# A change to a kernel

A Trainium2 kernel in Tile for eight cores. Each change is traced through the code before it is run; then its result is given, and at the end why.

## The inputs

From the reference program:

~~~python
D_MODEL = 1024
BATCH = 1
SEQ = 2048
DEPTH = 1
MIX_WIDTH = D_MODEL
ATT_WIDTH = MIX_WIDTH // 2
POOL_WIDTH = MIX_WIDTH - ATT_WIDTH
HEAD_DIM = 64
N_Q_HEADS = ATT_WIDTH // HEAD_DIM
N_KV_HEADS = 2
Q_PER_KV = N_Q_HEADS // N_KV_HEADS
KV_WIDTH = N_KV_HEADS * HEAD_DIM
Q_BLOCK = 128
GRID_W = 64
AXIS_ROPE_DIM = HEAD_DIM // 2
ROPE_THETA = 10000.0
POOL_WINDOWS = (2, 4, 8, 16)
N_POOL_GROUPS = len(POOL_WINDOWS)
POOL_GROUP_DIM = POOL_WIDTH // N_POOL_GROUPS
IN_PROJ_WIDTH = ATT_WIDTH + 2 * KV_WIDTH + POOL_WIDTH
D_FF = 2816
CONV_W = 3
N_MOD = 6
EPS = 1e-6
kernel_name = "hybrid_gqa_pool_convffn_adaln_block"
_drawn_inputs = setup_float32
def setup_float32(seed: int = 0) -> dict:
    key = jax.random.key(0)
    ks = jax.random.split(key, 16)
    f32 = jnp.float32
    nrm = lambda k, shape, s: jax.random.normal(k, shape, f32) * s
    return {
        "x": nrm(ks[0], (BATCH, SEQ, D_MODEL), 1.0),
        "c": nrm(ks[1], (BATCH, D_MODEL), 1.0),
        "w_ada": nrm(ks[2], (DEPTH, D_MODEL, N_MOD * D_MODEL), 0.5 * D_MODEL ** -0.5),
        "b_ada": nrm(ks[3], (DEPTH, N_MOD * D_MODEL), 0.01),
        "norm1_g": 1.0 + nrm(ks[4], (DEPTH, D_MODEL), 0.02),
        "w_in": nrm(ks[5], (DEPTH, D_MODEL, IN_PROJ_WIDTH), D_MODEL ** -0.5),
        "q_norm_g": 1.0 + nrm(ks[6], (DEPTH, HEAD_DIM), 0.02),
        "k_norm_g": 1.0 + nrm(ks[7], (DEPTH, HEAD_DIM), 0.02),
        "w_pool": nrm(ks[8], (DEPTH, N_POOL_GROUPS, POOL_GROUP_DIM, POOL_GROUP_DIM), POOL_GROUP_DIM ** -0.5),
        "pool_scale": 1.0 + nrm(ks[9], (DEPTH, POOL_WIDTH), 0.1),
        "w_out": nrm(ks[10], (DEPTH, MIX_WIDTH, D_MODEL), MIX_WIDTH ** -0.5),
        "norm2_g": 1.0 + nrm(ks[11], (DEPTH, D_MODEL), 0.02),
        "w_up": nrm(ks[12], (DEPTH, D_MODEL, 2 * D_FF), D_MODEL ** -0.5),
        "conv_w": nrm(ks[13], (DEPTH, CONV_W, 2 * D_FF), CONV_W ** -0.5),
        "conv_b": nrm(ks[14], (DEPTH, 2 * D_FF), 0.01),
        "w_down": nrm(ks[15], (DEPTH, D_FF, D_MODEL), D_FF ** -0.5),
    }
def setup_float32(seed=0):
    import zlib
    import numpy as np
    out = dict(_drawn_inputs(seed))
    spreads = {}
    factors = {'b_ada': 5.252,
     'norm1_g': 8.0,
     'q_norm_g': 8.0,
     'k_norm_g': 8.0,
     'pool_scale': 2.97,
     'norm2_g': 8.0,
     'conv_b': 34.441}
    for name, (base, spread) in spreads.items():
        noise = np.random.default_rng([zlib.crc32(name.encode()), seed]).standard_normal(out[name].shape)
        drawn = base * np.exp(spread * noise) if base else spread * noise
        out[name] = __import__('jax').numpy.asarray(drawn.astype(out[name].dtype))
    for name, factor in factors.items():
        out[name] = (out[name] * factor).astype(out[name].dtype)
    return out
def setup_inputs():
    return {k: jnp.asarray(v).astype(jnp.bfloat16) for k, v in setup_float32(0).items()}
~~~

## The kernel

This version passes the check below. Parts that the changes do not touch are left out, as marked.

~~~python
import numpy as np
import concourse.bass as bass
from concourse import mybir
from concourse.libnrt import PhysicalAddress, get_dma_mask_from_physical, logical_to_physical_core_id
F32 = mybir.dt.float32
BF = mybir.dt.bfloat16
FH = mybir.dt.float16
ACT = mybir.ActivationFunctionType
ALU = mybir.AluOpType
AX = mybir.AxisListType
NC = 8
T = 2048
D = 1024
TL = T // NC
KC = D // 128
DFF = 2816
MF = DFF // 128
EPS = 1e-6
GRP = [list(range(NC))]
WINS = (2, 4, 8, 16)
MA = 16
WARM = 17
MSC = 128.0
MSC2 = float(np.array([MSC, MSC], np.float16).view(np.float32)[0])
def input_shard_spec():
    sh = ("core_a", "core_b", "hbm")
    return {"c": (None, sh), "w_ada": (None, sh, None)}
ORDER = list(range(0, 64)) + list(range(192, 256)) + list(range(64, 192))
# ... lines 29 to 57 left out
def kernel(tc, ins, outs):
# ... lines 59 to 65 left out
    def after(inst, prev):
        tc.add_manual_dep(inst.ins, prev.ins.name, sync_dep, reason="order of loads")
        return inst
    with (
        tc.sbuf_pool(name="c", bufs=1) as cp,
        tc.sbuf_pool(name="xw", bufs=1, reuse_waits="tile") as xp,
        tc.sbuf_pool(name="uw", bufs=1, reuse_waits="tile") as up_,
    ):
# ... lines 74 to 76 left out
        pp_cm = tc.psum_pool(name="ps", bufs=1, reuse_waits="tile")
# ... lines 78 to 80 left out
        def banks(first, n=1, names="ps"):
            turn = [0]
            def tile(name=names, dt=F32):
                turn[0] += 1
                b = first[(turn[0] - 1) % len(first)]
                return pp.tile([128, n * (512 if dt == F32 else 1024)], dt, name=name, offset=b * 2048)
            return tile
        psA, psB, psV, psT = banks((0, 2), 2), banks((4, 5)), banks((6,)), banks((7,))
        turns = [7, 4, 5]
        def psR(name, dt=F32, hold=False):
            b = turns.pop(0)
            if not hold:
                turns.append(b)
            t = pp.tile([128, 512 if dt == F32 else 1024], dt, name=name, offset=b * 2048)
            return (t, b) if hold else t
        psL = banks((1, 3))
        psX, psP = banks((0, 2)), banks((1, 3, 4, 5))
        psU = banks((0, 2, 6, 7, 1, 3, 4, 5))
        mk = ep.tile([128, TL], FH, name="mk")
        mva = ep.tile([128, 2, 2, 65], BF, name="mva")
        KA = xp.tile([128, NC, 2, TL], FH, name="KA", offset=32768)
        VA = ep.tile([128, NC, 260], BF, name="VA")
        qA = [ep.tile([128, 4, 2, 128], FH, name=f"qA{t}") for t in range(2)]
        zt = [ep.tile([128, 128], FH, name=f"z{i}") for i in range(2)]
        hx = cp.tile([128, 10, 16], BF, name="hx")
        mhalf = cp.tile([128, 8], F32, name="mhalf")
        ut = [up_.tile([128, 512], FH, name=f"ut{i}", offset=53504 + i * 1024) for i in range(3)]
        bandh = up_.tile([128, 4, 128], FH, name="bandh", offset=61440)
        def constants():
            nc.vector.memset(ut[2][:], 0.0)
            nc.vector.memset(bandh[:], 0.0)
            nc.vector.memset(mhalf[:], -0.5)
            nc.vector.memset(mva[:], 1.0)
            for t in range(2):
                nc.vector.memset(qA[t][64:128, :, 0, :], 0.0)
                nc.vector.memset(qA[t][0:64, :, 1, :], 0.0)
                nc.vector.memset(zt[t][:], 0.0)
                nc.vector.memset(hx[:, 9 * t, :], 0.0)
        ORDERED = {mybir.EngineType.PE, mybir.EngineType.Activation, mybir.EngineType.DVE, mybir.EngineType.Pool}
# ... lines 120 to 122 left out
        one = cp.tile([128, 1], F32, name="one")
        nc.vector.memset(one[:], 1.0)
        warm = cp.tile([128, 1], F32, name="warm")
        nc.scalar.activation(warm[:], one[:], ACT.Exp)
        constants()
        c_sb = cp.tile([128, 1], BF, name="c_sb")
        nc.sync.dma_start(out=c_sb[:], in_=ins["c"][:, :].rearrange("o p -> p o"))
        wa = xp.tile([128, 6 * D], BF, name="wa", offset=0)
        nc.sync.dma_start(out=wa[:, 0 : 2 * D], in_=ins["w_ada"][0, :, 0 : 2 * D])
        xt = [cp.tile([128, D], BF, name=f"xt{i}") for i in range(2)]
        xh = cp.tile([16, D], BF, name="xh")
        tab = cp.tile([128, 384], F32, name="tab")
# ... lines 135 to 145 left out
        r1 = cp.tile([68, 128], BF, name="r1")
        r2 = cp.tile([128, 128], BF, name="r2")
        r3 = cp.tile([48, 128], BF, name="r3")
        gqk = cp.tile([128, 2, 64], BF, name="gqk")
# ... lines 150 to 157 left out
        wi = xp.tile([128, KC, 1280], BF, name="wi", offset=12288)
        wiv = ins["w_in"][0].rearrange("(k p) n -> p k n", p=128)
        ce = cp.tile([128, 1], F32, name="ce")
        nc.scalar.activation(ce[:], c_sb[:], ACT.Exp, scale=-1.0)
        nc.vector.tensor_scalar(ce[:], ce[:], 1e38, 1.0, ALU.min, ALU.add)
        cr = cp.tile([128, 1], F32, name="cr")
        nc.vector.reciprocal(cr[:], ce[:])
        ca = cp.tile([128, 1], FH, name="ca")
        nc.vector.tensor_mul(ca[:], c_sb[:], cr[:])
        mods = cp.tile([128, 48], F32, name="mods")
        ptl = cp.tile([128, 48], F32, name="ptl")
        pta = [cp.tile([128, NC, 16], F32, name="pta0"), cp.tile([128, NC, 32], F32, name="pta1")]
        def ada_mm(i):
            lo, hi = ((0, 16), (16, 48))[i]
            ps = psV("ada")
            for t in range(lo, hi):
                nc.tensor.matmul(ps[:, t : t + 1], lhsT=wa[:, t * 128 : (t + 1) * 128], rhs=ca[:], start=True, stop=True)
            return nc.scalar.copy(ptl[:, lo:hi], ps[:, lo:hi])
        def ada_ag(i):
            lo, hi = ((0, 16), (16, 48))[i]
            cm = tc.collective(replica_groups=GRP, shared_outs=[pta[i][:]], sems=1)
            cc = cm.__enter__()
            inc = cc.remote_dma_broadcast_einops(pta[i][:], ptl[:, lo:hi], remote_sem=cc.sems[0], repeat="R p f -> S p R f")
            trig = cc.last_trigger
            cc.wait_inc(cc.sems[0], inc, acquire=[pta[i][:]])
            return cm, trig
        def ada_sum(i):
            lo, hi = ((0, 16), (16, 48))[i]
            nc.vector.tensor_reduce(mods[:, lo:hi], pta[i][:].rearrange("p r t -> p t r"), AX.X, ALU.add)
            nc.vector.tensor_add(mods[:, lo:hi], mods[:, lo:hi], cols[:, lo:hi])
        cols = cp.tile([128, 68], F32, name="cols")
        cwc = cp.tile([128, 176], F32, name="cwc")
        first = ada_mm(0)
        cc_cm, trig = ada_ag(0)
        for o in (512, 0, 256):
            after(nc.sync.dma_start(out=wi[:, :, o : o + 256], in_=wiv[:, :, o : o + 256]), first if o == 512 else trig)
        after(nc.sync.dma_start(out=wa[:, 2 * D : 6 * D], in_=ins["w_ada"][0, :, 2 * D : 6 * D]), trig)
        nc.vector.memset(KA[64:128, :, 0, :].bitcast(F32), MSC2)
        nc.vector.memset(KA[0:64, :, 1, :].bitcast(F32), MSC2)
        idh = cp.tile([128, 128], FH, name="idh")
        nc.vector.tensor_copy(idh[:], idf)
        idb = cp.tile([128, 128], BF, name="idb")
        nc.vector.tensor_copy(idb[:], idf)
        sel = cp.tile([8, 8, 128], FH, name="sel")
# ... lines 202 to 204 left out
        band = up_.tile([128, 2, 4, TL], FH, name="band", offset=57344)
        wpl = cp.tile([128, 4, 128], BF, name="wpl")
        n1, n2 = cols[:, 48:56], cols[:, 56:64]
        psc, cvb = cols[:, 64:68], cwc[:, 132:176]
        a1 = cp.tile([128, 8], F32, name="a1")
        b1 = mods[:, 0:8]
        if True:
            def rstd_of(ms, name, w=1, parts=128):
                r = ep.tile([128, w], F32, name=name)
                nc.vector.tensor_scalar(r[0:parts], ms, EPS, None, ALU.add)
                nc.gpsimd.tensor_tensor(r[0:parts], r[0:parts], mhalf[0:parts, 0:w], ALU.pow)
                return r
            hT = up_.tile([128, KC, 272], FH, name="hT", offset=49152)
            psx = [psB(f"xT{i}", FH)[:].rearrange("p (k c) -> p k c", k=4) for i in range(2)]
            def norm1(i, xx, p):
                ms = ep.tile([128, 1], F32, name=f"ms{i}")
                sq = ep.tile([128, D], BF, name="sq", bufs=1, tag="sq")
                nc.scalar.activation(sq[0:p], xx[0:p, :], ACT.Square, scale=1.0 / 32, accum_out=ms[0:p])
                return ms
            def norm1_T(i, xx, p, r, out_of):
                xn = ep.tile([128, D], FH, name="xn", bufs=2 if i < 2 else 1, tag="xn" if i < 2 else "xnh")
                nc.vector.tensor_scalar(xn[0:p], xx[0:p, :], r[0:p], None, ALU.mult)
                for k in range(KC):
                    nc.tensor.transpose(out_of(k), xn[0:p, k * 128 : (k + 1) * 128], idh[0:p, 0:p])
                return xn
            wps = psA("warm")
            for i in range(2):
                r = rstd_of(norm1(i, xt[i], 128)[:], f"n1_{i}")
                xn = norm1_T(i, xt[i], 128, r, lambda k: psx[k // 4][:, k % 4, i * 128 : (i + 1) * 128])
                if i == 0:
                    pst = psT("rt", BF)
                    nc.tensor.transpose(pst[:, 0:68], r1[:, :], idb[0:68, 0:68])
                else:
                    nc.vector.tensor_copy(cols[:], pst[:, 0:68])
                for _ in range((5, 7)[i]):
                    nc.tensor.matmul(wps[:, 0:256], lhsT=idh[:], rhs=xn[:, 0:256], start=True, stop=True)
            cc_cm.__exit__(None, None, None)
            rg = cp.tile([128, 2, 2, 2, 64], F32, name="rg")
            gf = cp.tile([128, 2, 64], F32, name="gf")
# ... lines 244 to 267 left out
            def mean_sq(ps, nh, name):
                if ps is not None:
                    nc.scalar.activation(rsq[:, 0 : nh * 64], ps, ACT.Square, scale=0.125)
                ss = ep.tile([128, nh], F32, name=name)
                nc.vector.tensor_reduce(ss[:], rsq[:, 0 : nh * 64].rearrange("p (h d) -> p h d", d=64), AX.X, ALU.add)
                return rstd_of(ss[:], name + "r", nh)
            qp = [ep.tile([128, 512], FH, name=f"qp{t}") for t in range(2)]
            kr = ep.tile([128, 2, 128], FH, name="kr")
            kt1 = ep.tile([128, 2, 128], F32, name="kt1")
            kt2 = ep.tile([128, 2, 128], F32, name="kt2")
            ksq = ep.tile([128, 2, 128], F32, name="ksq")
            kss = ep.tile([128, 4], F32, name="kss")
            rsq = ep.tile([128, 512], F32, name="rsq")
            def q_mm(t, ps, ks):
                for k in ks:
                    nc.tensor.matmul(ps, lhsT=hT[:, k, t * 128 : (t + 1) * 128], rhs=wi[:, k, 0:512], start=k == 0, stop=k == KC - 1)
            def q_rope(t, ps):
                r = mean_sq(None, 8, f"q{t}")
                t1 = ep.tile([128, 512], F32, name="rt1", bufs=1, tag="rt1")
                t2 = ep.tile([128, 512], F32, name="rt2", bufs=1, tag="rt2")
                rope_of(ps, 8, t, 0, t1[:], t2[:])
                nc.vector.tensor_mul(
                    qp[t][:].rearrange("p (j g d) -> p j g d", g=2, d=64), t1[:].rearrange("p (g j d) -> p j g d", g=2, d=64),
                    r[:].rearrange("p (g j) -> p j g", g=2).unsqueeze(3).to_broadcast([128, 4, 2, 64]),
                )
            def q_rope_pool(t, ps):
                q = ep.tile([128, 512], F32, name="q_sb")
                nc.scalar.copy(q[:], ps)
                r = mean_sq(q[:], 8, f"q{t}")
                t1 = ep.tile([128, 512], F32, name="rt1", bufs=1, tag="rt1")
                t2 = ep.tile([128, 512], F32, name="rt2", bufs=1, tag="rt2")
                rope_of(q[:], 8, t, 0, t1[:], t2[:], nc.gpsimd)
                nc.gpsimd.tensor_mul(
                    qp[t][:].rearrange("p (j g d) -> p j g d", g=2, d=64), t1[:].rearrange("p (g j d) -> p j g d", g=2, d=64),
                    r[:].rearrange("p (g j) -> p j g", g=2).unsqueeze(3).to_broadcast([128, 4, 2, 64]),
                )
            def q_T(t):
                pt = (psR if t else psT)("qT", FH)
                for j in range(4):
                    nc.tensor.transpose(pt[:, j * 128 : (j + 1) * 128], qp[t][:, j * 128 : (j + 1) * 128], idh[:])
                ptv = pt[:, 0:512].rearrange("p (j c) -> p j c", j=4)
                nc.vector.tensor_copy(qA[t][0:64, :, 0, :], ptv[0:64])
                nc.vector.tensor_copy(qA[t][64:128, :, 1, :], ptv[64:128])
            pooled = up_.tile([128, 4, TL], BF, name="pooled", offset=63488)
            cat = ep.tile([128, 2, KC, 128], BF, name="cat")
            catT = [cat[:, t] for t in range(2)]
            def pool_in(t, ps, ks):
                for k in ks:
                    nc.tensor.matmul(ps[:, 0:512], lhsT=hT[:, k, t * 128 : (t + 1) * 128], rhs=wi[:, k, 768:1280], start=k == 0, stop=k == KC - 1)
                if ks[-1] == KC - 1:
                    nc.scalar.copy(ut[t][:], ps[:, 0:512])
            uhT = ep.tile([128, 4, 16], FH, name="uhT")
            def pool_halo():
                ps = psR("uh")
                for g in range(4):
                    for k in range(KC):
                        nc.tensor.matmul(ps[:, g * 16 : g * 16 + 16], lhsT=wi[:, k, 768 + g * 128 : 896 + g * 128], rhs=hT[:, k, 256:272], start=k == 0, stop=k == KC - 1)
                nc.scalar.copy(uhT[:], ps[:, 0:64].rearrange("p (g c) -> p g c", g=4))
            def pool_halo_T():
                ps = psR("uhT", FH)
                for g in range(4):
                    nc.tensor.transpose(ps[0:16, g * 128 : (g + 1) * 128], uhT[:, g, :], idh[:])
                nc.scalar.copy(ut[2][0:16, :], ps[0:16, 0:512])
            psum = {}
            def pool_sums(h, ps):
                psum[h] = ps
                for i in range(2):
                    g = 2 * h + i
                    for t in range(2):
                        nc.tensor.matmul(
                            ps[:, i * 256 : (i + 1) * 256], lhsT=ut[t][:, g * 128 : (g + 1) * 128], rhs=band[:, t, g, :],
                            start=i == 0 and t == 0, stop=i == 1 and t == 1, skip_group_check=True,
                        )
            def pool_sums_halo(h):
                ps = psum[h]
                for i in range(2):
                    g = 2 * h + i
                    nc.tensor.matmul(
                        ps[:, i * 256 : i * 256 + 128], lhsT=ut[2][:, g * 128 : (g + 1) * 128], rhs=bandh[:, g, :],
                        start=False, stop=True, skip_group_check=True,
                    )
                nc.scalar.copy(pooled[:, 2 * h : 2 * h + 2, :], ps[:].rearrange("p (g q) -> p g q", g=2))
            def pool_mix(h):
                ps = psR("pmix", F32)
                for i in range(2):
                    g = 2 * h + i
                    nc.tensor.matmul(ps[:, i * 256 : (i + 1) * 256], lhsT=wpl[:, g, :], rhs=pooled[:, g, :], start=True, stop=True)
                for i in range(2):
                    g = 2 * h + i
                    nc.scalar.mul(cat[:, :, 4 + g, :], ps[:, i * 256 : (i + 1) * 256].rearrange("p (t q) -> p t q", t=2), psc[:, g : g + 1])
            def halo_h():
                ht = ep.tile([128, KC, 16], F32, name="ht")
                nc.vector.tensor_mul(ht[:], psh[:].rearrange("p (k c) -> p k c", k=KC)[:, :, 0:16], a1[:].unsqueeze(2).to_broadcast([128, KC, 16]))
                nc.vector.tensor_add(hT[:, :, 256:272], ht[:], b1.unsqueeze(2).to_broadcast([128, KC, 16]))
            msh = norm1(2, xh, 16)
            ada_sum(0)
            nc.vector.scalar_tensor_tensor(a1[:], mods[:, 8:16], 1.0, n1, ALU.add, ALU.mult)
            for k in range(4):
                nc.vector.tensor_scalar(hT[:, k, 0:256], psx[0][:, k, :], a1[:, k : k + 1], b1[:, k : k + 1], ALU.mult, ALU.add)
                nc.scalar.activation(hT[:, k + 4, 0:256], psx[1][:, k, :], ACT.Identity, scale=a1[:, k + 4 : k + 5], bias=b1[:, k + 4 : k + 5])
            kvp = [psV("kv0"), psT("kv1")]
            for i, k in enumerate((0, 4, 1, 5, 2, 6, 3, 7)):
                for t in range(2):
                    nc.tensor.matmul(kvp[t][:, 0:256], lhsT=hT[:, k, t * 128 : (t + 1) * 128], rhs=wi[:, k, 512:768], start=i == 0, stop=i == KC - 1)
            q0 = psA("q0")[:, 0:512]
            q1 = psA("q1")[:, 0:512]
            psh = psB("xTh", FH)
            rh = rstd_of(msh[0:16], "n1_2", 1, 16)
            q_mm(0, q0, range(4))
            norm1_T(2, xh, 16, rh, lambda k: psh[:, k * 128 : k * 128 + 16])
            q_mm(0, q0, range(4, 8))
            cc_cm = tc.collective(replica_groups=GRP, shared_outs=[KA[:], VA[:], pta[1][:]], sems=3)
            cc = cc_cm.__enter__()
            for t in range(2):
                entered = nc.scalar.activation(ksq[:, t, :], kvp[t][:, 0:128], ACT.Square, scale=0.125)
                o = 768 + t * 256
                after(nc.sync.dma_start(out=wi[:, :, o : o + 256], in_=wiv[:, :, o : o + 256]), entered)
            rope_of(kvp[0][:, 0:128], 2, 0, 1, kt1[:, 0, :], kt2[:, 0, :], add=False)
            nc.vector.tensor_reduce(kss[:], ksq[:].rearrange("p t (h d) -> p (t h) d", d=64), AX.X, ALU.add)
            krs = rstd_of(kss[:], "kss_r", 4)
            rope_of(kvp[1][:, 0:128], 2, 1, 1, kt1[:, 1, :], kt2[:, 1, :], add=False)
            nc.vector.tensor_add(kt1[:], kt1[:], kt2[:])
            for t in range(2):
                nc.scalar.copy(mva[:, t, :, 0:64], kvp[t][:, 128:256].rearrange("p (g d) -> p g d", g=2))
            nc.vector.tensor_mul(
                kr[:].rearrange("p t (h d) -> p (t h) d", d=64), kt1[:].rearrange("p t (h d) -> p (t h) d", d=64),
                krs[:].unsqueeze(2).to_broadcast([128, 4, 64]),
            )
            q_mm(1, q1, range(2))
            pt = psT("kT", FH)
            for t in range(2):
                nc.tensor.transpose(pt[:, t * 128 : (t + 1) * 128], kr[:, t, :], idh[:])
            nc.scalar.copy(mk[:], pt[:, 0:256])
            nc.scalar.activation(rsq[:], q0, ACT.Square, scale=0.125)
            i1 = cc.remote_dma_broadcast_einops(KA[0:64, :, 0, :], mk[0:64, :], remote_sem=cc.sems[0], repeat="R p f -> S p R f")
            i1 += cc.remote_dma_broadcast_einops(KA[64:128, :, 1, :], mk[64:128, :], remote_sem=cc.sems[0], repeat="R p f -> S p R f")
            i2 = cc.remote_dma_broadcast_einops(VA[:], mva[:].rearrange("p t g d -> p (t g d)"), remote_sem=cc.sems[1], repeat="R p f -> S p R f")
            q_mm(1, q1, range(2, 8))
            q_rope(0, q0)
            second = ada_mm(1)
            i3 = cc.remote_dma_broadcast_einops(pta[1][:], ptl[:, 16:48], remote_sem=cc.sems[2], repeat="R p f -> S p R f")
            q_rope_pool(1, q1)
            halo_h()
            u0, u1 = psB("u0"), psV("u1")
            pool_in(0, u0, range(8))
            q_T(0)
            nc.gpsimd.tensor_copy(sel[:], idf[0:8, 0:8].unsqueeze(2).to_broadcast([8, 8, 128]))
            cc.wait_inc(cc.sems[0], i1, acquire=[KA[:]])
            cc.wait_inc(cc.sems[1], i2, acquire=[VA[:]])
            cc.wait_inc(cc.sems[2], i3, acquire=[pta[1][:]])
            cc_cm.__exit__(None, None, None)
            chain = [second] * 3
            def load(o, i):
                d = after(nc.sync.dma_start(out=o, in_=i), chain[-3])
                chain.append(d)
            att = [ep.tile([128, 8, 64], BF, name=f"att{t}") for t in range(2)]
            units = [(t, j) for t in range(2) for j in range(4)]
            mxs = {}
            def scores(c):
                u, ch = divmod(c, 4)
                t, j = units[u]
                if ch == 0:
                    mxs[u] = ep.tile([128, 4, 2], F32, name="mx", bufs=2, tag="mx")
                ps = psA("s")[:].rearrange("p (g n) -> p g n", g=2)
                for g in range(2):
                    p = slice(64 * g, 64 * g + 64)
                    nc.tensor.matmul(ps[:, 1 - g, :], lhsT=qA[t][p, j, g, :], rhs=KA[p, 2 * ch : 2 * ch + 2, g, :], start=True, stop=True)
                nc.vector.tensor_reduce(mxs[u][:, ch, :], ps, AX.X, ALU.max)
            def row_max(u):
                m2 = ep.tile([128, 2], F32, name="m2", bufs=2, tag="m2")
                nc.vector.tensor_reduce(m2[:], mxs[u][:].rearrange("p c g -> p g c"), AX.X, ALU.max)
                nc.vector.tensor_scalar(zt[u % 2][:].rearrange("p (a b) -> p a b", a=2)[:, :, 0], m2[:], -1.0 / MSC, None, ALU.mult)
            def max_rows(u):
                t, j = units[u]
                pz = psR("zT", FH)
                nc.tensor.transpose(pz[:, 0:128], zt[u % 2][:], idh[:])
                nc.scalar.copy(qA[t][64:128, j, 0, :], pz[64:128, 0:128])
                nc.scalar.copy(qA[t][0:64, j, 1, :], pz[0:64, 0:128])
            def probs(u, kp):
                t, j = units[u]
                st = psR("st")
                for i in range(4):
                    kk, g = i // 2, i % 2
                    nc.tensor.matmul(
                        st[:, i * 128 : (i + 1) * 128], lhsT=KA[:, kp, g, kk * 128 : (kk + 1) * 128], rhs=qA[t][:, j, g, :],
                        start=True, stop=True,
                    )
                pe = ep.tile([128, 512], BF, name="pe", tag="pe", bufs=7)
                nc.scalar.activation(pe[:], st[:], ACT.Exp)
                return pe
            def values(kp, pe, pv):
                for i in range(4):
                    kk, g = i // 2, i % 2
                    nc.tensor.matmul(
                        pv[:, g * 65 : g * 65 + 65], lhsT=pe[:, i * 128 : (i + 1) * 128],
                        rhs=VA[:, kp, kk * 130 + g * 65 : kk * 130 + g * 65 + 65],
                        start=kp == 0 and i == 0, stop=kp == 7 and i >= 2, skip_group_check=True,
                    )
            def normalise(u, pv):
                t, j = units[u]
                pvv = pv[:, 0:130].rearrange("p (g d) -> p g d", g=2)
                rs = ep.tile([128, 2], F32, name="rs", bufs=2, tag="rs")
                nc.vector.reciprocal(rs[:], pvv[:, :, 64])
                nc.vector.tensor_mul(
                    att[t][:].rearrange("p (g j) d -> p g j d", g=2)[:, :, j, :], pvv[:, :, 0:64],
                    rs[:].unsqueeze(2).to_broadcast([128, 2, 64]),
                )
            def conv_cols():
                pc = psR("ct", BF)
                nc.tensor.transpose(pc[:, 0:128], r2[:, :], idb[:])
                nc.tensor.transpose(pc[:, 128:176], r3[:, :], idb[0:48, 0:48])
                nc.scalar.copy(cwc[:], pc[:, 0:176])
            a2 = ep.tile([128, 8], F32, name="a2")
            b2 = mods[:, 24:32]
            gb = [ep.tile([128, D], FH, name="g1bc"), cp.tile([128, D], FH, name="g2bc")]
            g1b, g2b = gb
            gc = [ep.tile([128, 8], FH, name=f"gc{i}") for i in range(2)]
            gr = ep.tile([8, 2, 128], FH, name="gr")
            def other_mods():
                h = 4
                while h:
                    nc.gpsimd.tensor_add(pta[1][:, 0:h, :], pta[1][:, 0:h, :], pta[1][:, h : 2 * h, :])
                    h //= 2
                nc.gpsimd.tensor_add(mods[:, 16:48], pta[1][:, 0, :], cols[:, 16:48])
                for i, o in ((0, 16), (1, 40)):
                    nc.gpsimd.tensor_copy(gc[i][:], mods[:, o : o + 8])
                nc.gpsimd.tensor_scalar(a2[:], mods[:, 32:40], 1.0, 1.0, ALU.add, ALU.mult)
                nc.gpsimd.tensor_mul(a2[:], a2[:], n2)
            g2d = nc.dram_tensor("g2d", [8, 128], FH)
            def gates_T():
                pg = psR("gT", FH)
                for i in range(2):
                    nc.tensor.transpose(pg[0:8, i * 128 : (i + 1) * 128], gc[i][:], idh[:])
                nc.scalar.copy(gr[:], pg[0:8, 0:256].rearrange("p (i c) -> p i c", i=2))
                load(g2d[:, :], gr[:, 1, :])
                load(g2b[:], g2d[:, :].flatten().unsqueeze(0).to_broadcast([128, D]))
            def gate_bc(i, n):
                ps = psR("gbc", F32)
                for k in range(4):
                    nc.tensor.matmul(ps[:, k * 128 : (k + 1) * 128], lhsT=sel[:, n * 4 + k, :], rhs=gr[:, i, :], start=True, stop=True)
                nc.scalar.copy(gb[i][:, n * 512 : (n + 1) * 512], ps[:])
            x1 = [cp.tile([128, D], FH, name=f"x1_{t}") for t in range(2)]
            h2T = cp.tile([128, KC, 258], BF, name="h2T")
            hm = ep.tile([128, 16], BF, name="hm")
            def att_cols(t, ks, bank=None):
                af = att[t][:].rearrange("p h d -> p (h d)")
                pt = (bank or psR)("attT", BF)
                for i, k in enumerate(ks):
                    nc.tensor.transpose(pt[:, i * 128 : (i + 1) * 128], af[:, k * 128 : (k + 1) * 128], idb[:])
                nc.scalar.copy(catT[t][:, ks[0] : ks[-1] + 1 : ks[1] - ks[0], :], pt[:, 0 : len(ks) * 128].rearrange("p (k c) -> p k c", c=128))
            def mix_part(t, n, ps, ks, last):
                for k in ks:
                    nc.tensor.matmul(ps, lhsT=catT[t][:, k, :], rhs=wo[:, k, n * 512 : (n + 1) * 512], start=t == 0 and k == 4, stop=last and k == ks[-1])
            def fold_gate(n):
                for k in (4, 5, 6, 7, 0, 1, 2, 3):
                    w = wo[:, k, n * 512 : (n + 1) * 512]
                    nc.gpsimd.tensor_mul(w, w, g1b[:, n * 512 : (n + 1) * 512])
            def mix_x(t, n, ps):
                nc.tensor.matmul(ps, lhsT=idb[:], rhs=xt[t][:, n * 512 : (n + 1) * 512], start=True, stop=False)
            def squares(t, n, ps):
                if n == 0:
                    n2r[t] = ep.tile([128, 2], F32, name=f"s2_{t}")
                sq = ep.tile([128, 512], BF, name="sq2", bufs=2, tag="sq2")
                nc.scalar.activation(sq[:], ps, ACT.Square, scale=1.0 / 32, accum_out=n2r[t][:, n : n + 1])
            def squares_pool(n):
                sqs[n] = ep.tile([128, 512], F32, name=f"rt{n + 1}", bufs=1, tag=f"rt{n + 1}")
                xx = x1[0][:, n * 512 : (n + 1) * 512]
                nc.gpsimd.tensor_mul(sqs[n][:], xx, xx)
            sqs = {}
            def sums_dve(n):
                if n == 0:
                    n2r[0] = ep.tile([128, 2], F32, name="s2_0")
                nc.vector.tensor_reduce(n2r[0][:, n : n + 1], sqs[n][:], AX.X, ALU.add)
            def add_x(n, ps):
                sl = slice(n * 512, (n + 1) * 512)
                nc.vector.tensor_add(x1[0][:, sl], ps, xt[0][:, sl])
                turns.append(mixb[n])
            def copy_x1(t, n, ps):
                (nc.scalar.copy if t and n else nc.vector.tensor_copy)(x1[t][:, n * 512 : (n + 1) * 512], ps)
            n2r = {}
            dgs = {}
            def norm2_rstd(t):
                ss = n2r[t]
                s1 = ep.tile([128, 1], F32, name=f"s3_{t}")
                if t == 0:
# ... lines 553 to 555 left out
                    r = s1
                else:
                    nc.vector.tensor_add(s1[:], ss[:, 0:1], ss[:, 1:2])
                    r = rstd_of(s1[:], f"n2_{t}")
                dgs[t] = ep.tile([128, 128], FH, name=f"dg{t}")
                nc.vector.tensor_scalar(dgs[t][:], idh[:], r[:], None, ALU.mult)
            def norm2_T(t, h, ps):
                for i in range(4):
                    k = 4 * h + i
                    nc.tensor.matmul(ps[:, i * 128 : (i + 1) * 128], lhsT=x1[t][:, k * 128 : (k + 1) * 128], rhs=dgs[t][:], start=True, stop=True)
                n2r[t, h] = ps
            def norm2_out(t, ks):
                for k in ks:
                    s = n2r[t, k // 4][:, k % 4 * 128 : k % 4 * 128 + 128]
                    if t == 0:
                        o = h2T[:, k, 1:257].rearrange("p (a b) -> p a b", b=64)[:, 0:4:3, :]
                        nc.vector.tensor_scalar(o, s.rearrange("p (a b) -> p a b", b=64), a2[:, k : k + 1], b2[:, k : k + 1], ALU.mult, ALU.add)
                    elif k >= 4:
                        nc.scalar.activation(h2T[:, k, 65:193], s, ACT.Identity, scale=a2[:, k : k + 1], bias=b2[:, k : k + 1])
                    else:
                        nc.vector.tensor_scalar(h2T[:, k, 65:193], s, a2[:, k : k + 1], b2[:, k : k + 1], ALU.mult, ALU.add)
            def halo():
                nc.vector.tensor_copy(hm[:, 0:8], h2T[:, :, 1])
                nc.vector.tensor_copy(hm[:, 8:16], h2T[:, :, 256])
                with tc.collective(replica_groups=GRP, shared_outs=[hx[:]], sems=1) as cc:
                    inc = cc.remote_dma_broadcast_einops(hx[:, 1:9, :], hm[:], remote_sem=cc.sems[0], repeat="R p f -> S p R f")
                    cc.wait_inc(cc.sems[0], inc, acquire=[hx[:]])
            def halo_in():
                nc.gpsimd.tensor_copy(h2T[:, :, 0], hx[:, bass.ds(pid_p, 1), 8:16].rearrange("p o k -> p (o k)"))
                nc.gpsimd.tensor_copy(h2T[:, :, 257], hx[:, bass.ds(pid_p + 2, 1), 0:8].rearrange("p o k -> p (o k)"))
            mix, mixb = {}, {}
            plan = {}
            pre = {}
            KORD = (0, 4, 1, 5, 2, 6, 3, 7)
            def w_up(m, z, k):
                return wua[m // 2][:, k, z, m % 2 * 128 : m % 2 * 128 + 128] if m < MA else wub[:, k, z, (m - MA) * 128 : (m - MA + 1) * 128]
            def at(slot, f, *args):
                plan.setdefault(slot, []).append((f, args))
            def mix_start(t, n):
                if t == 0:
                    mix[t, n], mixb[n] = psR("mix", F32, True)
                    mix[t, n] = mix[t, n][:]
                else:
                    mix[t, n] = psX("mix")[:]
            at(1, gates_T)
            for n in range(2):
                at(3 + 4 * n, gate_bc, 0, n)
                at(3 + 4 * n, fold_gate, n)
                at(15 + 2 * n, pool_mix, n)
            at(9, q_T, 1)
            at(23, att_cols, 0, (0, 2))
            at(27, conv_cols)
            at(35, att_cols, 0, (1, 3))
            for n in range(2):
                at(39 + 8 * n, mix_start, 0, n)
                for i, ks in enumerate(((4, 5), (6, 7), (0, 1), (2, 3))):
                    at(39 + 8 * n + i, lambda n, ks, i: mix_part(0, n, mix[0, n], ks, i == 3), n, ks, i)
                at(43 + 8 * n, lambda n: add_x(n, mix[0, n]), n)
                at(44 + 8 * n, squares_pool, n)
                at(51 + 2 * n, sums_dve, n)
            at(53, norm2_rstd, 0)
            at(53, att_cols, 1, (0, 2), psL)
            for h in range(2):
                at(56 + 2 * h, lambda h: norm2_T(0, h, psL("h2T")), h)
                for i in range(2):
                    at(56 + 2 * h + i, norm2_out, 0, (4 * h + 2 * i, 4 * h + 2 * i + 1))
            at(60, halo)
            at(61, halo_in)
            for n in range(2):
                at(52 + n, mix_start, 1, n)
                at(52 + n, lambda n: mix_x(1, n, mix[1, n]), n)
                for i, ks in enumerate(((4, 5), (6, 7), (0, 2))):
                    at((54, 55, 56, 59, 61, 64)[2 * i + n], lambda n, ks: mix_part(1, n, mix[1, n], ks, False), n, ks)
            if True:
                load(band[:], band_d[bass.ds(nc.sync.snap(pid * 128), 128), :].rearrange("p (t g q) -> p t g q", t=2, g=4))
                load(bandh[0:16], bandh_d[bass.ds(nc.sync.snap(pid * 16), 16), :].rearrange("p (g q) -> p g q", g=4))
                load(wpl[:], ins["w_pool"][0].rearrange("g c d -> c g d"))
                pool_in(1, u1, range(3))
                scores(0)
                scores(1)
                pool_in(1, u1, range(3, 8))
                scores(2)
                pool_halo()
                scores(3)
                row_max(0)
                pool_sums(0, psV("sums"))
                pool_halo_T()
                scores(4)
                pool_sums(1, psB("sums"))
                scores(5)
                max_rows(0)
                pool_sums_halo(0)
                pool_sums_halo(1)
                other_mods()
                scores(6)
                load(r2[:, :], cwr[0:128, :])
                load(r3[0:4, :], cwr[128:132, :])
                load(r3[4:48, :], rows(ins["conv_b"][0, :]))
                wo = cp.tile([128, KC, D], BF, name="wo")
                wov = ins["w_out"][0].rearrange("(k p) n -> p k n", p=128)
                for k in range(0, KC, 2):
                    load(wo[:, k : k + 2, :], wov[:, k : k + 2, :])
                wuv = ins["w_up"][0].rearrange("(k p) (z n) -> p k z n", p=128, z=2)
                wua = [up_.tile([128, KC, 2, 256], BF, name=f"wua{i}", offset=i * 8192) for i in range(MA // 2)]
                for i in range(MA // 2):
                    for z in range(2):
                        load(wua[i][:, :, z, :], wuv[:, :, z, i * 256 : (i + 1) * 256])
                wdv = ins["w_down"][0].rearrange("(k p) n -> p k n", p=128)
                wd0 = xp.tile([128, 16, D], BF, name="wd0", offset=0)
                for k in range(0, 16, 4):
                    load(wd0[:, k : k + 4, :], wdv[:, k : k + 4, :])
                pes, pvs = {}, {}
                def pv_step(s2):
                    u2, kp2 = divmod(s2, 8)
                    if kp2 == 0:
                        pvs[u2] = psV("pv")
                    values(kp2, pes.pop(s2), pvs[u2])
                for s in range(66):
                    u, kp = divmod(s, 8)
                    if s >= 10 and kp == 2:
                        normalise(u - 1, pvs.pop(u - 1))
                    if kp % 2 == 0 and s + 14 < 64:
                        scores(s // 2 + 7)
                    if kp == 1 and u + 1 < 8:
                        row_max(u + 1)
                    if kp == 5 and u + 1 < 8:
                        max_rows(u + 1)
                    if s < 64:
                        pes[s] = probs(u, kp)
                    if kp == 4 and s < 64:
                        pv_step(s - 4)
                        pv_step(s - 3)
                    if 2 <= s < 66 and kp not in (2, 3):
                        pv_step(s - 2)
                    for f, args in plan.get(s, ()):
                        f(*args)
                todo = [(m, z, k) for m in range(2) for z in range(2) for k in KORD]
                def ahead(n):
                    for m, z, k in todo[:n]:
                        if k == 0:
                            pre[m, z] = psP("pre")
                        ps = pre[m, z]
                        for c in (slice(0, 65), slice(193, 258)):
                            nc.tensor.matmul(ps[:, c], lhsT=w_up(m, z, k), rhs=h2T[:, k, c], start=k == 0 and c.start == 0, stop=k == 7, skip_group_check=True)
                    del todo[:n]
                ahead(9)
                normalise(7, pvs.pop(7))
                att_cols(1, (1, 3))
                ahead(8)
                for n in range(2):
                    mix_part(1, n, mix[1, n], (1, 3), True)
                ahead(15)
                wps = psV("warm")
                for i in range(4):
                    nc.tensor.matmul(wps[:], lhsT=idb[:], rhs=xt[1][:, 0:512], start=True, stop=True)
                squares(1, 0, mix[1, 0])
                copy_x1(1, 0, mix[1, 0])
                squares(1, 1, mix[1, 1])
                copy_x1(1, 1, mix[1, 1])
                norm2_rstd(1)
                for h in range(2):
                    norm2_T(1, h, (psT, psV)[h]("h2T"))
                norm2_out(1, range(KC))
                ms_cm.__exit__(None, None, None)
        ep_cm.__exit__(None, None, None)
        with tc.sbuf_pool(name="late", bufs=1, reuse_waits="tile") as lp:
            wub = lp.tile([128, KC, 2, (MF - MA) * 128], BF, name="wub")
            for z in range(2):
                nc.sync.dma_start(out=wub[:, :, z, :], in_=wuv[:, :, z, MA * 128 :])
            wd1 = xp.tile([128, 6, D], BF, name="wd1", offset=32768)
# ... lines 726 to 728 left out
            aT = lp.tile([128, MF, TL], BF, name="aT")
            halves = {}
            def gated(m):
                gate, val = halves.pop(m)
                sg = lp.tile([128, TL], BF, name="sg", tag="sg", bufs=3)
                nc.scalar.activation(sg[:], gate[:], ACT.Silu)
                nc.gpsimd.tensor_mul(aT[:, m, 0:128].rearrange("p (a b) -> p a b", b=64), ends(sg[:]), ends(val[:]))
                nc.gpsimd.tensor_mul(aT[:, m, 128:256], sg[:, 64:192], val[:, 64:192])
            for m in range(MF):
                pss = [pre.get((m, z)) or psU("u") for z in range(2)]
                res = []
                for z, f in enumerate((m, MF + m)):
                    ps = pss[z]
                    c = slice(65, 193) if (m, z) in pre else slice(0, 258)
                    for k in KORD:
                        nc.tensor.matmul(ps[:, c], lhsT=w_up(m, z, k), rhs=h2T[:, k, c], start=k == 0 and (m, z) not in pre, stop=k == 7, skip_group_check=True)
                    t0 = lp.tile([128, TL], F32, name="t0", tag="t0", bufs=4)
                    cw = lambda i: cwc[:, i * 44 + f : i * 44 + f + 1]
                    nc.scalar.activation(t0[:], ps[:, 1:257], ACT.Identity, scale=cw(1), bias=cvb[:, f : f + 1])
                    nc.vector.scalar_tensor_tensor(t0[:], ps[:, 0:256], cw(0), t0[:], ALU.mult, ALU.add)
                    t2 = lp.tile([128, TL], F32 if z == 0 else BF, name="t2", tag=f"t2{z}", bufs=3)
# ... lines 750 to 756 left out
            evs = [up_.tile([128, NC, w], BF, name=f"ev{i}", offset=i * 8192) for i, (t, c0, w) in enumerate(pieces)]
            ov = out[0].rearrange("(r s) d -> s r d", s=TL)
            with tc.collective(replica_groups=GRP, shared_outs=[e[:] for e in evs], sems=len(pieces)) as cc:
                for i, (t, c0, w) in enumerate(pieces):
# ... lines 761 to 764 left out
                    to = lp.tile([128, 512], F32, name="to", bufs=2, tag="to")
                    nc.vector.tensor_mul(to[:, 0:w], ps[:, 0:w], g2b[:, sl])
                    ob = lp.tile([128, w], BF, name=f"ob{i}")
                    nc.vector.tensor_add(ob[:], to[:, 0:w], x1[t][:, sl])
                    ev = evs[i]
                    for arm in tc.SwitchCoreId([mybir.EngineType.Pool, mybir.EngineType.SP], n=128):
                        rank = arm.logical % NC
                        root = logical_to_physical_core_id(arm.logical - rank, arm.node_id_4)
                        if rank:
# ... lines 774 to 777 left out
                            )
                        else:
                            inc = sum(
                                bin(get_dma_mask_from_physical(logical_to_physical_core_id(arm.logical + r, arm.node_id_4), root)).count("1")
# ... lines 782 to 784 left out
                            cc.wait_inc(cc.sems[i], inc, acquire=[ev[:]])
                            sp = ((0, 64, 0), (64, 128, 192)) if t == 0 else ((0, 128, 64),)
                            for p0, p1, s0 in sp:
                                nc.sync.dma_start(out=ov[s0 : s0 + p1 - p0, 0, sl], in_=ob[p0:p1, :])
# ... lines 789 to 791 left out
~~~

## The check

Each version is built for the chip and then run in the instruction-level simulator with its race detector on. The run must end, and the outputs must be finite and agree with the reference within bounds. A version can fail by a data race, a semaphore race, a deadlock, NaN or inf, wrong values, a read of memory that it has not written, or a refusal by the build. The simulator fills memory that was never written with NaN and refuses most reads of bytes that still belong to an earlier tile. Tile gives a tile its slot at its first write; tiles of one tag take their slots in the order in which the code first writes them, while other ready work may be reordered; a deadlock over slots is found when the kernel is built.

## Change 1, to the kernel above

~~~diff
--- before.py
+++ after.py
@@ -306,8 +306,9 @@
                 for j in range(4):
                     nc.tensor.transpose(pt[:, j * 128 : (j + 1) * 128], qp[t][:, j * 128 : (j + 1) * 128], idh[:])
                 ptv = pt[:, 0:512].rearrange("p (j c) -> p j c", j=4)
-                nc.vector.tensor_copy(qA[t][0:64, :, 0, :], ptv[0:64])
-                nc.vector.tensor_copy(qA[t][64:128, :, 1, :], ptv[64:128])
+                copy = nc.vector.tensor_copy if t else nc.scalar.copy
+                copy(qA[t][0:64, :, 0, :], ptv[0:64])
+                copy(qA[t][64:128, :, 1, :], ptv[64:128])
             pooled = up_.tile([128, 4, TL], BF, name="pooled", offset=63488)
             cat = ep.tile([128, 2, KC, 128], BF, name="cat")
             catT = [cat[:, t] for t in range(2)]
@@ -394,11 +395,11 @@
                 krs[:].unsqueeze(2).to_broadcast([128, 4, 64]),
             )
             q_mm(1, q1, range(2))
+            nc.scalar.activation(rsq[:], q0, ACT.Square, scale=0.125)
             pt = psT("kT", FH)
             for t in range(2):
                 nc.tensor.transpose(pt[:, t * 128 : (t + 1) * 128], kr[:, t, :], idh[:])
             nc.scalar.copy(mk[:], pt[:, 0:256])
-            nc.scalar.activation(rsq[:], q0, ACT.Square, scale=0.125)
             i1 = cc.remote_dma_broadcast_einops(KA[0:64, :, 0, :], mk[0:64, :], remote_sem=cc.sems[0], repeat="R p f -> S p R f")
             i1 += cc.remote_dma_broadcast_einops(KA[64:128, :, 1, :], mk[64:128, :], remote_sem=cc.sems[0], repeat="R p f -> S p R f")
             i2 = cc.remote_dma_broadcast_einops(VA[:], mva[:].rearrange("p t g d -> p (t g d)"), remote_sem=cc.sems[1], repeat="R p f -> S p R f")
@@ -406,11 +407,12 @@
             q_rope(0, q0)
             second = ada_mm(1)
             i3 = cc.remote_dma_broadcast_einops(pta[1][:], ptl[:, 16:48], remote_sem=cc.sems[2], repeat="R p f -> S p R f")
+            u0, u1 = psB("u0"), psV("u1")
+            pool_in(0, u0, range(5))
             q_rope_pool(1, q1)
+            q_T(0)
+            pool_in(0, u0, range(5, 8))
             halo_h()
-            u0, u1 = psB("u0"), psV("u1")
-            pool_in(0, u0, range(8))
-            q_T(0)
             nc.gpsimd.tensor_copy(sel[:], idf[0:8, 0:8].unsqueeze(2).to_broadcast([8, 8, 128]))
             cc.wait_inc(cc.sems[0], i1, acquire=[KA[:]])
             cc.wait_inc(cc.sems[1], i2, acquire=[VA[:]])
@@ -597,6 +599,8 @@
                     mix[t, n] = mix[t, n][:]
                 else:
                     mix[t, n] = psX("mix")[:]
+            at(0, pool_sums_halo, 0)
+            at(1, pool_sums_halo, 1)
             at(1, gates_T)
             for n in range(2):
                 at(3 + 4 * n, gate_bc, 0, n)
@@ -605,7 +609,7 @@
             at(9, q_T, 1)
             at(23, att_cols, 0, (0, 2))
             at(27, conv_cols)
-            at(35, att_cols, 0, (1, 3))
+            at(36, att_cols, 0, (1, 3))
             for n in range(2):
                 at(39 + 8 * n, mix_start, 0, n)
                 for i, ks in enumerate(((4, 5), (6, 7), (0, 1), (2, 3))):
@@ -630,24 +634,21 @@
                 load(band[:], band_d[bass.ds(nc.sync.snap(pid * 128), 128), :].rearrange("p (t g q) -> p t g q", t=2, g=4))
                 load(bandh[0:16], bandh_d[bass.ds(nc.sync.snap(pid * 16), 16), :].rearrange("p (g q) -> p g q", g=4))
                 load(wpl[:], ins["w_pool"][0].rearrange("g c d -> c g d"))
-                pool_in(1, u1, range(3))
                 scores(0)
                 scores(1)
-                pool_in(1, u1, range(3, 8))
+                pool_in(1, u1, range(5))
                 scores(2)
-                pool_halo()
+                pool_in(1, u1, range(5, 8))
                 scores(3)
                 row_max(0)
+                pool_halo()
+                scores(4)
                 pool_sums(0, psV("sums"))
                 pool_halo_T()
-                scores(4)
+                max_rows(0)
                 pool_sums(1, psB("sums"))
                 scores(5)
-                max_rows(0)
-                pool_sums_halo(0)
-                pool_sums_halo(1)
                 other_mods()
-                scores(6)
                 load(r2[:, :], cwr[0:128, :])
                 load(r3[0:4, :], cwr[128:132, :])
                 load(r3[4:48, :], rows(ins["conv_b"][0, :]))
@@ -670,13 +671,15 @@
                     if kp2 == 0:
                         pvs[u2] = psV("pv")
                     values(kp2, pes.pop(s2), pvs[u2])
+                pace = {1: 6, 2: 7, 4: 8, 6: 9, 8: 10, 9: 11, 11: 12, 13: 13}
+                pace.update({2 * (c - 7): c for c in range(14, 32)})
                 for s in range(66):
                     u, kp = divmod(s, 8)
                     if s >= 10 and kp == 2:
                         normalise(u - 1, pvs.pop(u - 1))
-                    if kp % 2 == 0 and s + 14 < 64:
-                        scores(s // 2 + 7)
-                    if kp == 1 and u + 1 < 8:
+                    if s in pace:
+                        scores(pace[s])
+                    if kp == (3 if u == 0 else 2 if u == 1 else 1) and u + 1 < 8:
                         row_max(u + 1)
                     if kp == 5 and u + 1 < 8:
                         max_rows(u + 1)
~~~

### Trace

1. The diff, hunk by hunk.
 - `q_T`: the two copies out of the PSUM tile `pt` go to ScalarE for t=0 and stay on VectorE for t=1. They write `qA[t]` partitions 0:64 and 64:128.
 - `rsq` Square moves ahead of the `kT` transposes. It reads q0 and writes `rsq`.
 - `u0, u1` are named earlier. `pool_in(0)` is split into k 0-4 and 5-7, `q_T(0)` goes between the parts, and `halo_h` goes after them.
 - `plan`: `pool_sums_halo(0)` is placed at slot 0 and `pool_sums_halo(1)` at slot 1, ahead of `gates_T`. `att_cols(0,(1,3))` moves from slot 35 to 36.
 - Prologue: `pool_in(1)`, `pool_halo`, `pool_sums` and `max_rows(0)` are reordered. Both halo sums and `scores(6)` leave it.
 - Loop: a `pace` table issues the scores. `row_max` moves to kp 3 for u=0 and kp 2 for u=1.

2. `q_T(0)` on ScalarE. Does the engine have access? ScalarE reads PSUM and writes SBUF, and the start partitions 0 and 64 match on both sides. `pt` is `psT`, bank 7. The earlier owner `kT` is last read by `nc.scalar.copy(mk[:], pt[:, 0:256])`, which precedes it in the code. `qp[0]` is written by `q_rope(0, q0)`, also earlier. The zero halves of `qA` come from `constants()`. Closed.

3. The `rsq` move. q0 is complete after `q_mm(0, q0, range(4, 8))`. The reader is the `tensor_reduce` in `mean_sq(None, 8, "q0")`, inside `q_rope(0, q0)`, still later. The next writer is `q_rope_pool`'s Square, which Tile orders behind that reduce. The body of `rope_of` is left out, but its arguments are unchanged. Closed.

4. `pool_in(0)` and `halo_h`. u0 is the fourth printed `psB` call: xT0→4, xT1→5, xTh→4, u0→5. Bank 5 was last read by the `hT` activations from `psx[1]`. `pool_in(0)` reads `hT` columns 0:128 only, so `halo_h`, which writes 256:272, may follow it. Columns 256:272 are first read by `pool_halo`, which still comes after `halo_h`. The accumulation in bank 5 is interrupted only by transposes to bank 7, and `first_mm` clears bits in its own bank alone. Closed by `start=k == 0` on one bank.

5. `u1` is bank 6. The previous tile there is `ada(1)`, read by the copy into `ptl`. u1 is first written in `pool_in(1, u1, range(5))` after `scores(1)`, and is copied to `ut[1]` when k reaches 7, ahead of `pool_sums(0, psV("sums"))`, the next tile of bank 6. Closed.

6. The pace table. Scores 0-5 precede the loop. Scores 6 and 7 come at s=1 and 2, and 8 to 13 at s=4, 6, 8, 9, 11, 13. Chunks 14 to 31 come at s=14 to 48.
 - `row_max(1)` at s=3 needs chunks 4-7, the last at s=2.
 - `row_max(2)` at s=10 needs 8-11, the last at s=9.
 - `row_max(3)` at s=17 needs 12-15, the last at s=16.
 - Last trip: `row_max(7)` at s=49 needs 28-31, the last at s=48.
 The `mx` tag has two slots: `mxs[2]` is created at s=4 after `row_max(0)`, `mxs[3]` at s=11 after `row_max(1)`. `qA[1]` is first needed by chunk 16 at s=18, and `q_T(1)` sits at slot 9. Closed.

7. `att_cols(0,(1,3))` at 36. `normalise(3)` runs at s=34, so `att[0]` is complete. `catT[0]` columns 1 and 3 are used from slot 41 on. Closed.

8. Moved halo sums: which PSUM tiles stay open, and until when? `pool_sums(0)` holds bank 6. `pool_sums_halo(0)` runs in slot 0, and the first `pv` tile in bank 6 appears at s=4 through `pv_step(0)`. Half 0 closes there.

9. Half 1. `pool_sums(1, psB("sums"))` is the fifth printed `psB` call, so its bank is 4. The tile is kept in `psum[1]` and used again by `pool_sums_halo(1)`: a matmul with `start=False` and then `nc.scalar.copy(pooled[:, 2 * h : 2 * h + 2, :], ...)`. Its last accesses are now in slot 1.

10. Which banks does `psR` hand out meanwhile? `turns = [7, 4, 5]`; each call without hold pops the head and appends it.
 - `pool_halo`: 7, leaving [4, 5, 7].
 - `pool_halo_T`: 4, leaving [5, 7, 4].
 - `max_rows(0)`: 5, leaving [7, 4, 5].
 - s=0, `probs(0, 0)`: `st` in 7, leaving [4, 5, 7].
 - s=1, `probs(0, 1)`: `st` in bank 4.
 The loop body runs `pes[s] = probs(u, kp)` before `for f, args in plan.get(s, ())`. At s=1 the new `st` is therefore written in bank 4 ahead of `pool_sums_halo(1)` in the code, while the sums tile in that bank is still open.

11. Could the bank count be off by a call in a left-out line? The starting code gives a cross-check. There `max_rows(0)` (bank 5) stood between `pool_sums(1)` and `pool_sums_halo(1)`, which is harmless with sums in 4 and would conflict with sums in 5. Both halo sums ran before `probs(0, 0)`, so the turn returned to bank 4 only after the release. The printed count agrees with that.

12. What happens at the collision? The `st` tile at offset 8192 needs the sums tile released, and the release depends on all accessors of the sums tile. Of these, the halo matmuls and the ScalarE copy are traced after `probs(0, 1)`. The set `ORDERED` names PE and Activation. The lines that use it are left out; its name points to code order on those queues. On TensorE, the first matmul of `probs(0, 1)` then waits for the release, and the halo matmul that must precede the release stands behind it on the same queue. The Trainium skill on TensorE says MATMULs start and complete in program order, so the halo matmul cannot overtake. The wait closes on itself.

13. Could another line break the cycle? The next `psR` calls (`gates_T`, `probs(0, 2)`) come later. No hold removes 4 from `turns` before `mix_start` at slot 39. Only moving the halo matmul ahead of the `st` matmuls would break it; `ORDERED` stands against that for PE.

14. Weighing. Steps 2 to 8 leave nothing open. Steps 9 to 12 give a cycle over PSUM bank 4 at s=1: `st` waits for a tile whose last users follow it in TensorE's order. With code order kept this is certain on every schedule and would be found at the build. The remaining doubt is the unprinted use of `ORDERED`: a scheduler free to reorder PE could lift the halo matmul ahead. The forecast is a deadlock over the slot of bank 4.

Verdict before the run: it deadlocks (chance of passing: 10 in 100).

### Result

The version deadlocked.

~~~text
concourse.bass_interp.DeadlockException: Deadlock detected!
Tile wd1_1813 (needed by I-1814, InstDMACopy from kernel.py::729) is waiting for a slot of tag 'offset=32768 bytes=12288 bufs=1 align_bytes=32' of pool 'xw' (bufs=1); live tiles on the bytes of that tag's free slots: KA_117.
Tile st_663 (needed by I-664, InstMatmult from kernel.py::453) is waiting for a slot of tag 'offset=8192 bytes=2048 bufs=1 align_bytes=32' of pool 'ps' (bufs=1); all of that tag's slots are held by sums_595.
Tile wua6_626 (needed by I-640, InstDMACopy from kernel.py::423) is waiting for a slot of tag 'offset=49152 bytes=8192 bufs=1 align_bytes=32' of pool 'uw' (bufs=1); live tiles on the bytes of that tag's free slots: ut2_127.
Tile wua7_627 (needed by I-642, InstDMACopy from kernel.py::423) is waiting for a slot of tag 'offset=57344 bytes=8192 bufs=1 align_bytes=32' of pool 'uw' (bufs=1); live tiles on the bytes of that tag's free slots: bandh_128.
If the tiles on a line above must be live at the same time, raise bufs= for their tag or give some of them another tag.
If tiles on the same bytes must be live at the same time, give one of them other bytes, for example with offset= or a larger ring window.
Core 0, ins I-643, InstDMACopy from kernel.py::423 deadlocked waiting for instruction I-640, InstDMACopy from kernel.py::423 to complete in instruction I-643
Core 0, ins I-645, InstDMACopy from kernel.py::423 deadlocked waiting for instruction I-641, InstDMACopy from kernel.py::423 to complete in instruction I-645
Core 0, ins I-658, InstTensorCopy from kernel.py::350 deadlocked waiting for instruction I-642, InstDMACopy from kernel.py::423 to start in instruction I-658
Core 0, ins I-665, InstMatmult from kernel.py::453 deadlocked waiting for instruction I-664, InstMatmult from kernel.py::453 to start in instruction I-665
Core 0, ins I-666, InstMatmult from kernel.py::453 deadlocked waiting for instruction I-664, InstMatmult from kernel.py::453 to start in instruction I-666
[cut]
~~~

## Trying a fix

Steps 9 to 12 found half of it: `st_663` waits for `sums_595`, which `at(1, pool_sums_halo, 1)` keeps open. I-658, at line 350, waits for I-642, the load of `wua7_627`; by count it is likely half 0's `pooled` copy. `pooled` occupies bytes 63488 to 65536, `wua[7]` 57344 to 65536. Overlapping tiles keep first writes in code order, and both `at` lines put the first write of `pooled` behind the loads. It must then outwait `wua[7]`, whose last use needs the mix fed by `pooled`. A repair needs half 1 ahead of `probs(0, 1)`, or its sums tile and that `st` in different banks, and `pooled` off the `wua` bytes. Slot 0 gives the first. In `xw`, `KA` ends at 40960 and `wd1` at 45056, so `pooled` fits between, keeping the halo sums in the loop.

~~~diff
--- before.py
+++ after.py
@@ -310,5 +310,5 @@
                 copy(qA[t][0:64, :, 0, :], ptv[0:64])
                 copy(qA[t][64:128, :, 1, :], ptv[64:128])
-            pooled = up_.tile([128, 4, TL], BF, name="pooled", offset=63488)
+            pooled = xp.tile([128, 4, TL], BF, name="pooled", offset=40960)
             cat = ep.tile([128, 2, KC, 128], BF, name="cat")
             catT = [cat[:, t] for t in range(2)]
@@ -601,5 +601,5 @@
                     mix[t, n] = psX("mix")[:]
             at(0, pool_sums_halo, 0)
-            at(1, pool_sums_halo, 1)
+            at(0, pool_sums_halo, 1)
             at(1, gates_T)
             for n in range(2):
~~~

Bank 4 is released in slot 0, before `probs(0, 1)`. The loads of `wua[6]` and `wua[7]` wait only for `ut2` and `bandh`, last read in slot 0. `pooled` takes 2048 bytes at 40960, ending at 43008; of the printed tiles only `wd1` overlaps it, written after `pool_mix` in slot 17. The window does not grow. The risk is a left-out tile on those bytes, or a fault hidden behind the two cycles; neither looks likely. Chance of passing: 86 in 100.

The patched version passed the check.

The run confirms that both edits together let the build finish and the check pass; neither was tested alone, and the patched version was not run on a chip. It cures the fault for the check and gives up half 1's place in slot 1. "wait only for `ut2` and `bandh`" is false: `hT`, `ut[0]`, `ut[1]` and `band` share those bytes too, though their readers precede the loads in code. "A repair needs" `pooled` "off the `wua` bytes" is too strict: with both halo sums in slot 0, tracing the loads of `wua[7]` after that slot would also put the first write of `pooled` ahead of them. That version was not run.

## Why change 1 failed

The rule that decides bank 4, from the message and the checker's statement: a tile gets its slot at its first write, once the earlier holder is released, and that release needs all of the holder's users. The rule for `pooled`, settled from the tools' source: of tiles placed by offset that overlap, first writes keep program order, each waiting for the last use of those written earlier. Before the change both halo sums preceded the loads and the loop.

On a chip. The build stops while the instructions are being ordered, so no program exists and nothing reaches a chip.

The trace in hindsight. The forecast was right. Steps 9 to 12 decided it. Step 8, "Half 0 closes there", is false: its copy is the first write of `pooled`, and the wait on the earlier-written `wua[7]` keeps it from closing. Step 13, "Only moving the halo matmul ahead of the `st` matmuls would break it", misses this second wait, which such a move leaves; step 14's "leave nothing open" and its remaining doubt fall with it. With Activation in code order too, as the name `ORDERED` suggests, moving the matmul alone would not free even bank 4: the ScalarE copy that must precede the release of the sums tile stands behind the Exp of `probs(0, 1)`. Step 12 rested on the unprinted use of `ORDERED`; the result agrees with code order. The trace named no second fault; the patched version has neither wait.

To carry over. When a tile's last users are moved later past other allocations, replay the bank rotation up to the new place, and compare the byte ranges and first-write order of every tile those users write or still hold with tiles loaded in between.
